# A change to a kernel

A Trainium2 kernel in Tile for eight cores. Each change is traced through the code before it is run; then its result is given, and at the end why.

## The inputs

From the reference program:

~~~python
D_MODEL = 1024
BATCH = 1
SEQ = 512
DEPTH = 2
HEAD_DIM = 64
ROPE_THETA = 10000.0
GRID_W = 64
EPS = 1e-6
NEG_INF = -1e30
A_HEADS = 8
A_KV_HEADS = 2
A_BLOCK = 128
LRU_WIDTH = 512
LRU_BLOCKS = 8
LRU_BLOCK_W = LRU_WIDTH // LRU_BLOCKS
LRU_C = 8.0
CONV_W = 4
CONV_LEFT = 2
C_HEADS = 8
C_KV_HEADS = 2
C_HALF_WINDOW = 128
C_BLOCK = 128
D_PATTERNS = ((128, 1), (512, 4), (2048, 16))
D_GROUPS = 3
D_HEADS = 4
D_BLOCK = 64
N_BRANCH = 4
MLP_HIDDEN = 4 * D_MODEL
IN_SIZES = (
    A_HEADS * HEAD_DIM, A_KV_HEADS * HEAD_DIM, A_KV_HEADS * HEAD_DIM,
    LRU_WIDTH, LRU_WIDTH,
    C_HEADS * HEAD_DIM, C_KV_HEADS * HEAD_DIM, C_KV_HEADS * HEAD_DIM,
    D_GROUPS * D_HEADS * HEAD_DIM, D_GROUPS * D_HEADS * HEAD_DIM, D_GROUPS * D_HEADS * HEAD_DIM,
    N_BRANCH * D_MODEL,
)
N_IN = sum(IN_SIZES)
kernel_name = "hybrid_parallel_gated_encoder"
_drawn_inputs = setup_float32
def setup_float32(seed: int = 0) -> dict:
    key = jax.random.key(0)
    ks = jax.random.split(key, 20)
    f32 = jnp.float32
    def nrm(k, shape, scale):
        return jax.random.normal(k, shape, f32) * scale
    a0 = jax.random.uniform(ks[9], (DEPTH, 2, LRU_WIDTH), f32, 0.9, 0.999)
    p = a0 ** (1.0 / LRU_C)
    lru_lambda = jnp.log(p) - jnp.log1p(-p)
    return {
        "x": nrm(ks[0], (BATCH, SEQ, D_MODEL), 1.0),
        "norm_mix_g": 1.0 + nrm(ks[1], (DEPTH, D_MODEL), 0.02),
        "w_in": nrm(ks[2], (DEPTH, D_MODEL, N_IN), D_MODEL ** -0.5),
        "gate_bias": nrm(ks[3], (DEPTH, N_BRANCH, D_MODEL), 0.02),
        "qk_norm_g": 1.0 + nrm(ks[4], (DEPTH, 2, HEAD_DIM), 0.02),
        "conv_w": nrm(ks[5], (DEPTH, CONV_W, LRU_WIDTH), CONV_W ** -0.5),
        "conv_b": nrm(ks[6], (DEPTH, LRU_WIDTH), 0.02),
        "lru_gate_w": nrm(ks[7], (DEPTH, 2, 2, LRU_BLOCKS, LRU_BLOCK_W, LRU_BLOCK_W), LRU_BLOCK_W ** -0.5),
        "lru_gate_b": nrm(ks[8], (DEPTH, 2, 2, LRU_WIDTH), 0.02),
        "lru_lambda": lru_lambda,
        "sink_logit": nrm(ks[10], (DEPTH, C_HEADS), 1.0),
        "w_proj_a": nrm(ks[11], (DEPTH, A_HEADS * HEAD_DIM, D_MODEL), (A_HEADS * HEAD_DIM) ** -0.5),
        "w_proj_b": nrm(ks[12], (DEPTH, LRU_WIDTH, D_MODEL), LRU_WIDTH ** -0.5),
        "w_proj_c": nrm(ks[13], (DEPTH, C_HEADS * HEAD_DIM, D_MODEL), (C_HEADS * HEAD_DIM) ** -0.5),
        "w_proj_d": nrm(ks[14], (DEPTH, D_HEADS * HEAD_DIM, D_MODEL), (D_HEADS * HEAD_DIM) ** -0.5),
        "w_out": nrm(ks[15], (DEPTH, D_MODEL, D_MODEL), D_MODEL ** -0.5),
        "norm_mlp_g": 1.0 + nrm(ks[16], (DEPTH, D_MODEL), 0.02),
        "w_mlp1": nrm(ks[17], (DEPTH, D_MODEL, MLP_HIDDEN), D_MODEL ** -0.5),
        "w_mlp2": nrm(ks[18], (DEPTH, MLP_HIDDEN, D_MODEL), MLP_HIDDEN ** -0.5),
        "norm_final_g": 1.0 + nrm(ks[19], (D_MODEL,), 0.02),
    }
def setup_float32(seed=0):
    import zlib
    import numpy as np
    out = dict(_drawn_inputs(seed))
    spreads = {}
    factors = {'gate_bias': 8.0,
     'qk_norm_g': 8.0,
     'lru_gate_b': 8.0,
     'sink_logit': 8.0,
     'norm_final_g': 2.871}
    for name, (base, spread) in spreads.items():
        noise = np.random.default_rng([zlib.crc32(name.encode()), seed]).standard_normal(out[name].shape)
        drawn = base * np.exp(spread * noise) if base else spread * noise
        out[name] = __import__('jax').numpy.asarray(drawn.astype(out[name].dtype))
    for name, factor in factors.items():
        out[name] = (out[name] * factor).astype(out[name].dtype)
    return out
def setup_inputs():
    return {k: jnp.asarray(v).astype(jnp.bfloat16) for k, v in setup_float32(0).items()}
~~~

## The kernel

This version passes the check below. Parts that the changes do not touch are left out, as marked.

~~~python
import numpy as np
import ml_dtypes
import concourse.bass as bass
from concourse import mybir
BF = mybir.dt.bfloat16
F32 = mybir.dt.float32
ALU = mybir.AluOpType
AF = mybir.ActivationFunctionType
AX = mybir.AxisListType
GROUPS = [list(range(8))]
CORES = ("core_a", "core_b", "hbm")
NEG = -1e30
# ... lines 13 to 37 left out
def _tables():
    t = np.arange(512)
    rc, rs = _rope(t // 64, 32)
    cc, cs = _rope(t % 64, 32)
    sc, ss = _rope(t, 64)
# ... lines 43 to 56 left out
        pc, ps = s_c[:, tt], s_s[:, tt]
# ... lines 58 to 71 left out
    i2 = np.zeros((128, 128))
    i2[:64, 64:] = np.eye(64)
    i2[64:, 64:] = np.eye(64)
    pair = np.kron(np.ones((2, 2)), np.eye(64))
    blk = np.kron(eye2, np.ones((64, 64)))
# ... lines 77 to 89 stand in the diff
        for b in range(2):
            tq = 4 * i + 2 * b + p
            rows.append(neg(np.abs(tq[:, None] - t[None, :]) <= 64))
        m0.append(np.stack(rows, 1))
    out["mask_0"] = np.stack(m0, 0)
    dd = i[:, None] - i[None, :]
# ... lines 96 to 98 left out
def kernel(tc, ins, outs):
# ... lines 100 to 102 left out
    V, S, G, T = nc.vector, nc.scalar, nc.gpsimd, nc.tensor
    tabs = {}
    for k, v in _tables().items():
        dt = np.float32 if k == "tab_a" else ml_dtypes.bfloat16
        tabs[k] = nc.inline_tensor(np.ascontiguousarray(v.astype(dt)), name=k)
    cpool = tc.tile_pool(name="const", bufs=1)
    wpool = tc.tile_pool(name="weights", bufs=1)
# ... lines 110 to 116 stand in the diff
            return pm.tile(list(shape), dt, name=name, tag="mm")
        def big():
            return pb.tile([128, 2, 512], F32, name="sbig", tag="sbig")
        def at(shape, dt, name, tag=None, bufs=None):
            return ap.tile(list(shape), dt, name=name, tag=tag or name, **({"bufs": bufs} if bufs else {}))
        def dep(later, first):
            tc.add_manual_dep(later.ins, first.ins.name, mybir.DependencyInfo(
                mybir.DependencyClass.Sync, mybir.DependencyReason.DATA), reason="pace loads")
        xres = ct([128, 512], F32, "xres")
        x16 = at([128, 512], BF, "x16", tag="mg")
# ... lines 127 to 129 left out
        S.dma_start(out=mats[:], in_=tabs["mats"][:, :, :])
        gmix = ct([128, 2, 512], BF, "gmix")
# ... lines 132 to 134 left out
        ident, _, blk, i2, _, r_s = (mats[:, j, :] for j in range(6))
        W = []
        w_in = ins["w_in"]
        for l in range(2):
            W.append({
                "in": wp.tile([128, 8, 1600], BF, name=f"win{l}"),
                "ab": wp.tile([128, 8, 128], BF, name=f"wab{l}"),
                "cd": wp.tile([128, 8, 128], BF, name=f"wcd{l}"),
            })
        hd, kv, dh, gd = pid * 64, (pid // 4) * 64, (pid // 2) * 64, pid * 128
# ... lines 145 to 157 stand in the diff
            wv = w_in[l].rearrange("(k p) c -> p k c", p=128)
            for dst, n, base, step in WIN[a:b]:
                pend.append((W[l]["in"][:, :, dst:dst + n], wv[:, :, bass.ds(step + base, n)]))
# ... lines 161 to 164 left out
        def queue_rest(l):
            wo = wp.tile([128, 8, 1024], BF, name="wo", tag="wo")
            w1 = wp.tile([128, 8, 512], BF, name="w1", tag="w1")
            w2 = wp.tile([128, 4, 1024], BF, name="w2", tag="w2")
            for t, nm, step in ((wo, "w_out", 2), (w1, "w_mlp1", 4), (w2, "w_mlp2", 2)):
                src = ins[nm][l].rearrange("(k p) c -> p k c", p=128)
                for k in range(0, t.shape[1], step):
                    pend.append((t[:, k:k + step, :], src[:, k:k + step, :]))
            W[l].update(wo=wo, w1=w1, w2=w2)
        def load(n, after=None):
            for j in range(min(n, len(pend))):
                dst, src = pend.pop(0)
                d = nc.sync.dma_start(out=dst, in_=src)
                if after is not None and j == 0:
                    dep(d, after)
# ... lines 180 to 185 left out
        vec = ct([128, NVEC], F32, "vec")
        def vload(key, off, n, src, lo=0, hi=128):
            r0 = VEC[key] + off
# ... lines 189 to 196 stand in the diff
        vload("convb", 0, 2, ins["conv_b"][:, :], 64, 128)
        for l in range(2):
            for d in range(2):
                vload("lgb", 2 * l, 2, ins["lru_gate_b"][l, d], 64 * d, 64 * d + 64)
# ... lines 201 to 240 stand in the diff
            t = ct([128, 1], F32, name)
            V.memset(t[:], val)
# ... lines 243 to 246 left out
        xpad = ct([64, 516], BF, "xpad")
# ... lines 248 to 250 left out
        sink = ct([128, 2], F32, "sink")
        lgbh = ct([128, 4], F32, "lgbh")
        gbh = ct([128, 8], F32, "gbh")
        sp4 = ct([128, 2], F32, "sp4")
        sp4n = ct([128, 2], F32, "sp4n")
        dg = ct([64, 2, 4, 128], BF, "dg")
        convw, convb, qkg = vecs("convw", 8), vecs("convb", 2), vecs("qkg", 2)
# ... lines 258 to 279 left out
        def exchange(dst_all, parts):
            with tc.collective(replica_groups=GROUPS, shared_outs=dst_all, sems=len(parts)) as cc:
                incs = []
                for j, (dst, src, kw) in enumerate(parts):
# ... lines 284 to 289 stand in the diff
        KO = [(c, i, 4 * (i // 2) + 2 * c + i % 2) for c in range(2) for i in range(4)]
        def sumsq(x, parts):
            ssq = at([128, 2], F32, "ssq")
            for c, sl in enumerate(parts):
# ... lines 294 to 308 left out
            return t[:, 2 * c:2 * c + 2, :].rearrange("p q (h t) -> p h q t", h=2)
        def mix_gather(l, x):
# ... lines 311 to 316 stand in the diff
            for q in range(4):
                T.matmul(pt[:, q, :], xg[:, 128 * q:128 * q + 128], dr[:], start=True, stop=True)
# ... lines 319 to 321 left out
            hl = at([128, 2, 4, 8, 64], BF, "hnlo", tag="b1")
            def v4(t):
                return t.rearrange("p (h q) t -> p h q t", h=2)
            mark = V.tensor_copy(v4(hi[0][:]), hq(pt, 0))
# ... lines 326 to 331 stand in the diff
                (hl[:].rearrange("p c k r t -> p (c k) r t"), lo[:].rearrange("p c k t -> p (c k) t"), lf)])
            f = [t[:].rearrange("p k r t -> p k (r t)") for t in hn]
            g = [hl[:, c].rearrange("p k r t -> p k (r t)") for c in range(2)]
            return f, g, mark
        def mlp_gather(l):
# ... lines 337 to 340 left out
            hn = [at([128, 4, 8, 64], BF, f"hn{c}") for c in range(2)]
            g = vecs("gnorm", 16).rearrange("p (l h q) -> p l h q", l=2, h=2)[:, l]
            for c in range(2):
# ... lines 344 to 350 stand in the diff
            return [t[:].rearrange("p k r t -> p k (r t)") for t in hn], r2
        ACT_ONLY = {mybir.EngineType.Activation}
        L, R = slice(0, 64), slice(64, 128)
        def layer(l, x):
# ... lines 355 to 363 stand in the diff
            def proj(c0, n, name, src=None):
                ps = mm((n, 512), F32, name)
                for c, i, k in KO:
                    T.matmul(ps[:], win[:, k, c0:c0 + n], hn[c][:, i, :], start=(c == 0 and i == 0), stop=(c == 1 and i == 3))
                return ps
            def proj_par(c0, n, name):
                ps = mm((n, 256), F32, name)
                for c, i, k in KO:
# ... lines 372 to 382 stand in the diff
            y2 = at([128, 512], BF, "y2")
            gy = y2
# ... lines 385 to 400 stand in the diff
                T.matmul(psg[:], gw[:, l, g].rearrange("p d e -> p (d e)"), xc[0:64, :], start=True, stop=True)
# ... lines 402 to 465 stand in the diff
                return t
            def recip_diag(ls, n, name):
                ri = at([128, n], F32, name + "r")
                V.reciprocal(ri[:], ls[:])
                d = at([128, n, 128], BF, name)
# ... lines 471 to 478 stand in the diff
            sc = []
            for n2 in range(2):
                base = 128 * n2
                sp = big()
# ... lines 483 to 566 stand in the diff
            for b in range(2):
# ... lines 568 to 573 stand in the diff
            for b in range(2):
                bs = slice(128 * b, 128 * b + 128)
                for g in range(2):
                    gs = slice(64 * g, 64 * g + 64)
                    T.matmul(s1[:, g, bs], q12[gs, bs], k12[gs, bs], start=False, stop=(b == 1))
# ... lines 579 to 589 stand in the diff
                for kb in range(4):
                    T.matmul(pt[:, kb, :], pa[:, n, 128 * kb:128 * kb + 128], da[:, n, :], start=True, stop=True)
                if n % 2:
# ... lines 593 to 609 stand in the diff
                for kb in range(4):
# ... lines 611 to 620 stand in the diff
                    T.matmul(pod[R, b, :], v12[:, b, 64 * g:64 * g + 64], pd1[:, b, g, :], start=(g == 0), stop=False)
                for kb in range(4):
# ... lines 623 to 638 stand in the diff
                ps = {b: mm(name="pj") for b in pairs}
                for r in range(8):
                    for b in pairs:
                        wt, yt = (wab, yab) if b < 2 else (wcd, ycd)
                        s = (L, R, L, R)[b]
                        if b < 3:
                            T.matmul(ps[b][:], wt[s, r, :], yt[s, r, :], start=(r == 0), stop=(r == 7))
                        elif r < 4:
                            mv = yt[s, 2 * r:2 * r + 2, 0:256].rearrange("p q (b i) -> p i b q", b=2)
# ... lines 648 to 661 stand in the diff
            pso = mm(name="pso")
            wo = W[l]["wo"]
            for r in range(8):
# ... lines 665 to 670 stand in the diff
            pm1 = [mm(name="m1") for _ in range(4)]
# ... lines 672 to 683 left out
            for c in range(2):
                ms, mrv = msb[:, c], mrb[:, c]
                for s2 in range(4):
# ... lines 687 to 693 left out
                    if s2 % 2:
                        mark = V.tensor_copy(ms[:, 2 * s2:2 * s2 + 2, :], ps[:])
                    else:
                        mark = S.activation(ms[:, 2 * s2:2 * s2 + 2, :], ps[:], AF.Copy)
                    pace(1, mark)
# ... lines 699 to 715 stand in the diff
            q = nc.sync if h == 0 else nc.scalar
            q.dma_start(out=out_dram[0].rearrange("(r t) d -> t r d", r=8)[:, :, 512 * h:512 * h + 512],
                        in_=allo[64 * h:64 * h + 64, :, :])
~~~

## The check

Each version is built for the chip and then run in the instruction-level simulator with its race detector on. The run must end, and the outputs must be finite and agree with the reference within bounds. A version can fail by a data race, a semaphore race, a deadlock, NaN or inf, wrong values, a read of memory that it has not written, or a refusal by the build. The simulator fills memory that was never written with NaN and refuses most reads of bytes that still belong to an earlier tile. Tile gives a tile its slot at its first write; tiles of one tag take their slots in the order in which the code first writes them, while other ready work may be reordered; a deadlock over slots is found when the kernel is built. The race detector takes semaphore waits and drains, with what follows from them, as order. Queue order serves between TensorE's matmuls and transposes, except in the row-tile case below; on another engine it does not order a compute instruction's write after an earlier compute instruction's read, whatever the distance. It also counts as data races, when nothing orders them, two engines on one PSUM bank and 32-partition quadrant, reads included; two matmuls from different row tiles of one tiling mode into one bank and quadrant; and two Pool instructions in which different Q7 cores both read or both write the same 16 partitions, the cores being counted from each operand's start partition. A wait on an engine's compute instruction covers its earlier compute instructions. Most reads of SBUF or PSUM bytes last written under another tensor's name are refused, padding included.

## Change 1, to the kernel above

~~~diff
--- before.py
+++ after.py
@@ -77,13 +77,7 @@
     out["mats"] = np.stack([np.eye(128), pair / 1024, blk, i2, np.kron(eye2, rot("a")), np.kron(eye2, rot("s"))], 1)
     def neg(valid):
         return np.where(valid, 0.0, NEG)
-    mc = []
-    for n in range(4):
-        base = 0 if n < 2 else 128
-        q = 128 * n + i[:, None]
-        k = base + np.arange(384)[None, :]
-        mc.append(neg(np.abs(q - k) <= 128))
-    out["mask_c"] = np.stack(mc, 1)
+    out["mask_c"] = neg(np.abs(i[:, None] - np.arange(640)[None, :] + 256) <= 128)
     m0 = []
     for p in range(2):
         rows = []
@@ -110,7 +104,9 @@
     apool = tc.tile_pool(name="acts", bufs=1)
     pmm = tc.tile_pool(name="pmm", bufs=4, space=bass.MemoryType.PSUM)
     pbig = tc.tile_pool(name="pbig", bufs=2, space=bass.MemoryType.PSUM)
-    with cpool as cp, wpool as wp, apool as ap, pmm as pm, pbig as pb:
+    E = mybir.EngineType
+    order = tc.manual_schedule(engines={E.SP, E.Activation, E.PE, E.DVE})
+    with cpool as cp, wpool as wp, apool as ap, pmm as pm, pbig as pb, order:
         def ct(shape, dt, name):
             return cp.tile(list(shape), dt, name=name)
         def mm(shape=(128, 512), dt=F32, name="mm"):
@@ -145,13 +141,13 @@
         GATE = [(1088 + 128 * b, 128, 4864 + 1024 * b, gd) for b in range(4)]
         WIN = [
             (256, 64, 768, hd), (320, 64, 1280, hd),
+            (128, 64, 1792, hd), (192, 64, 2304, kv),
             (0, 64, 0, hd), (64, 64, 512, kv), GATE[0],
-            (128, 64, 1792, hd), (192, 64, 2304, kv),
+            (640, 64, 3328, dh),
             (384, 64, 640, kv), (448, 64, 2432, kv), (512, 64, 4096, dh),
-            (576, 64, 2560, dh), (640, 64, 3328, dh), GATE[1],
-            (704, 64, 2816, dh), (768, 64, 3072, dh),
+            (576, 64, 2560, dh), (704, 64, 2816, dh), (768, 64, 3072, dh),
             (832, 64, 3584, dh), (896, 64, 3840, dh),
-            (960, 64, 4352, dh), (1024, 64, 4608, dh), GATE[2], GATE[3],
+            (960, 64, 4352, dh), (1024, 64, 4608, dh), GATE[1], GATE[2], GATE[3],
         ]
         pend = []
         def queue_in(l, a=0, b=None):
@@ -189,8 +185,7 @@
             pend.append((vraw[r0:r0 + n, lo:hi], src))
         def vecs(key, n):
             return vec[:, VEC[key]:VEC[key] + n]
-        queue_in(0, 0, 4)
-        load(3)
+        queue_in(0, 0, 2)
         vload("qkg", 0, 2, ins["qk_norm_g"].rearrange("l j d -> l (j d)"))
         vload("convw", 0, 8, ins["conv_w"].rearrange("l j c -> (l j) c"), 0, 64)
         vload("convb", 0, 2, ins["conv_b"][:, :], 0, 64)
@@ -201,40 +196,36 @@
         vload("lam", 0, 2, ins["lru_lambda"].rearrange("l d c -> l (d c)"))
         vload("gbias", 0, 8, ins["gate_bias"].rearrange("l b c -> (l b) c"))
         vload("gnorm", 0, 16, ins["norm_mlp_g"].rearrange("l (k c) -> (l k) c", c=128))
+        queue_in(0, 2, 7)
+        load(18)
         gw = ct([64, 2, 2, 2, 64], BF, "gw")
         tab_a = ct([128, 2, 512], F32, "tab_a")
-        for l in range(2):
-            for d in range(2):
-                pend.append((gw[:, l, :, d, :], ins["lru_gate_w"][l, d, :, 0].rearrange("g c e -> c g e")))
-            if l == 0:
-                queue_in(0, 4, 5)
-                pend.append((tab_a[:], tabs["tab_a"][:, :, :]))
         tab_c = ct([128, 2, 512], BF, "tab_c")
         tk0 = ct([64, 2, 512], BF, "tk0")
         par = pid % 2
         td = ct([128, 4, 256], BF, "td")
-        mskc = ct([128, 4, 384], BF, "mskc")
+        mskc = ct([128, 640], BF, "mskc")
         msk0 = ct([128, 2, 512], BF, "msk0")
         msk12 = ct([128, 4, 128], BF, "msk12")
         sinkr = ct([128, 2], BF, "sinkr")
-        gfin16 = ct([128, 512], BF, "gfin16")
-        queue_in(0, 5, 7)
         pend.append((tab_c[:], tabs["tab_c"][:, :, :]))
-        queue_in(0, 7, 12)
+        for l in range(2):
+            for d in range(2):
+                pend.append((gw[:, l, :, d, :], ins["lru_gate_w"][l, d, :, 0].rearrange("g c e -> c g e")))
+        pend.append((tab_a[:], tabs["tab_a"][:, :, :]))
+        queue_in(0, 7, 8)
+        pend.append((mskc[:], tabs["mask_c"][:, :]))
+        queue_in(0, 8, 11)
         pend.append((tk0[:], tabs["tab_k0"][:, :, :]))
         pend.append((sinkr[:], ins["sink_logit"].rearrange("l o -> o l").broadcast_to([128, 2])))
         pend.append((td[:], tabs["tab_d"][bass.ds(par, 1)].rearrange("o p a t -> p (o a) t")))
-        queue_in(0, 12, 13)
-        pend.append((mskc[:], tabs["mask_c"][:, :, :]))
-        queue_in(0, 13, 19)
+        queue_in(0, 11, 18)
         pend.append((msk0[:], tabs["mask_0"][bass.ds(par, 1)].rearrange("o p b t -> p (o b) t")))
         pend.append((msk12[:], tabs["mask_12"][:, :, :]))
-        queue_in(0, 19, 21)
+        queue_in(0, 18)
+        phase1 = len(pend)
         queue_proj(0)
         queue_rest(0)
-        for h in range(2):
-            pend.append((gfin16[64 * h:64 * h + 64, :],
-                         ins["norm_final_g"][512 * h:512 * h + 512].unsqueeze(0).broadcast_to([64, 512])))
         queue_in(1)
         queue_proj(1)
         def col(val, name):
@@ -284,6 +275,10 @@
                     incs.append(cc.remote_dma_broadcast_einops(dst, src, remote_sem=cc.sems[j], **kw))
                 for j, (dst, src, kw) in enumerate(parts):
                     cc.wait_inc(cc.sems[j], incs[j], acquire=[dst])
+        def warm(n):
+            ps = mm(name="warm")
+            for _ in range(n):
+                T.matmul(ps[:], ident, gmix[:, 0, :], start=True, stop=True)
         REP = dict(repeat="R p f -> S p R f")
         REPK = dict(repeat="R p k t -> S p k R t")
         HALF = (slice(0, 256), slice(256, 512))
@@ -311,6 +306,7 @@
             xg = at([128, 512], F32, "xg", tag="qs")
             V.tensor_tensor(xg[:], x[:], gmix[:, l, :], op=ALU.mult)
             r = rstd_of(x)
+            warm(8)
             dr = at([128, 128], F32, "dr")
             V.tensor_scalar(dr[:], ident32[:], r[:], None, op0=ALU.mult)
             pt = mm((128, 4, 128), F32, "pt")
@@ -326,6 +322,7 @@
             S.activation(v4(hi[1][:]), hq(pt, 1), AF.Copy)
             for c in range(2):
                 V.tensor_tensor(v4(lo[:, c]), hq(pt, c), v4(hi[c][:]), op=ALU.subtract)
+            warm(12)
             lf = dict(repeat="R p c t -> S p c R t")
             exchange([hn[0][:], hn[1][:], hl[:]], [
                 (hn[0][:], hi[0][:], REPK), (hn[1][:], hi[1][:], REPK),
@@ -344,7 +341,9 @@
                 V.tensor_tensor(hi[c][:].rearrange("p (h q) t -> p h q t", h=2), hq(pt, c),
                                 g[:, :, 2 * c:2 * c + 2].unsqueeze(3).broadcast_to([128, 2, 2, 64]), op=ALU.mult)
             exchange([hn[0][:], hn[1][:]], [(hn[c][:], hi[c][:], REPK) for c in range(2)])
+            warm(4)
             ps = sumsq(xres, HALF)
+            warm(8)
             r2 = at([128, 1], F32, "rstd2")
             V.tensor_scalar(r2[:], ps[:], EPS, None, op0=ALU.add)
             V.reciprocal(r2[:], r2[:])
@@ -355,9 +354,8 @@
             win, wab, wcd = W[l]["in"], W[l]["ab"], W[l]["cd"]
             hn, hl, mark = mix_gather(l, x)
             if l == 0:
-                load(12, mark)
+                load(phase1, mark)
                 derive()
-                load(8)
                 V.tensor_copy(xres[:], x16[:])
             def pace(n, ins_):
                 load(n, ins_)
@@ -372,11 +370,16 @@
                     mv = hn[c][:, i, :].rearrange("p (i b q) -> p q b i", b=2, q=2)[:, bass.ds(ppar, 1)].rearrange("p q b i -> p (q b) i")
                     T.matmul(ps[:], win[:, k, c0:c0 + n], mv, start=(c == 0 and i == 0), stop=(c == 1 and i == 3))
                 return ps
-            gt = at([128, 4, 512], BF, "gt")
-            def gate(b):
-                ps = proj(1088 + 128 * b, 128, "gps")
-                return S.activation(gt[:, b, :], ps[:], AF.Tanh, scale=0.5, bias=gbh[:, 4 * l + b:4 * l + b + 1])
-            bxy = proj(256, 128, "bxy")
+            def accum(ps, c0, src, cs, first, last, n=128):
+                for c in cs:
+                    for i in range(4):
+                        k = 4 * (i // 2) + 2 * c + i % 2
+                        T.matmul(ps[:], win[:, k, c0:c0 + n], src[c][:, i, :], start=(first and c == 0 and i == 0), stop=(last and c == 1 and i == 3))
+            bxy, qkc = mm(name="bxy"), mm(name="qkc")
+            accum(bxy, 256, hn, (0,), True, False)
+            accum(qkc, 128, hn, (0,), True, False)
+            accum(bxy, 256, hn, (1,), False, True)
+            accum(qkc, 128, hn, (1,), False, True)
             S.activation(xpad[:, 2:514], bxy[0:64, :], AF.Copy)
             yv = at([128, 512], BF, "yv")
             S.activation(yv[R, :], bxy[R, :], AF.Copy)
@@ -385,16 +388,36 @@
             G.tensor_tensor(y2[R], yv[R], yv[R], op=ALU.mult)
             G.tensor_scalar(y2[R], y2[R], 0.044715, 1.0, op0=ALU.mult, op1=ALU.add)
             G.tensor_tensor(y2[R], y2[R], yv[R], op=ALU.mult)
+            def rope(ps, cs, sn, outs_):
+                n, f = ps.shape[0], ps.shape[1]
+                t = at([n, f], BF, "re", bufs=2)
+                S.activation(t[:], ps[:], AF.Copy)
+                a1 = at([n, f], BF, "rope1", bufs=2)
+                G.tensor_tensor(a1[:], t[:], cs, op=ALU.mult)
+                def turn():
+                    pr = mm((n, f), F32, "rot")
+                    T.matmul(pr[:], r_s[0:n, 0:n], t[:], start=True, stop=True)
+                    def fin():
+                        a2_ = at([n, f], BF, "rope2")
+                        V.tensor_tensor(a2_[:], pr[:], sn, op=ALU.mult)
+                        res = []
+                        for nm, sl in outs_:
+                            o = at([sl.stop - sl.start, f], BF, nm)
+                            V.tensor_tensor(o[:], a1[sl, :], a2_[sl, :], op=ALU.add)
+                            res.append(o)
+                        return res
+                    return fin
+                return turn
+            psc = mm(name="conv")
+            for t in range(4):
+                T.matmul(psc[:], dg[:, l, t, :], xpad[:, t:t + 512], start=(t == 0), stop=(t == 3))
+            turn = rope(qkc, tab_c[:, 0, :], tab_c[:, 1, :], [("qc", L), ("kc", R)])
+            xc = at([128, 512], BF, "xc")
+            S.activation(xc[:], psc[:], AF.Identity, bias=convb[:, l:l + 1])
+            fin = turn()
             psa = mm(name="qka")
-            for j, h in enumerate((hn, hl)):
-                if j == 1:
-                    psc = mm(name="conv")
-                    for t in range(4):
-                        T.matmul(psc[:], dg[:, l, t, :], xpad[:, t:t + 512], start=(t == 0), stop=(t == 3))
-                    xc = at([128, 512], BF, "xc")
-                    S.activation(xc[:], psc[:], AF.Identity, bias=convb[:, l:l + 1])
-                for c, i, k in KO:
-                    T.matmul(psa[:], win[:, k, 0:128], h[c][:, i, :], start=(j == 0 and c == 0 and i == 0), stop=(j == 1 and c == 1 and i == 3))
+            accum(psa, 0, hn, (0, 1), True, False)
+            qc, kc = fin()
             th = []
             for g in range(2):
                 psg = mm(name="lg")
@@ -402,64 +425,39 @@
                 tg = at([128, 512], F32, f"tg{g}")
                 S.activation(tg[:], psg[:], AF.Tanh, scale=0.5, bias=lgbh[:, 2 * l + g:2 * l + g + 1])
                 th.append(tg)
+            accum(psa, 0, hl, (0, 1), False, True)
+            sq = at([128, 512], BF, "sq")
+            S.activation(sq[:], psa[:], AF.Square)
+            qs = at([128, 512], F32, "qs")
+            S.activation(qs[:], psa[:], AF.Copy, scale=qkg[:, l:l + 1])
             a = at([128, 512], F32, "lru_a")
             S.activation(a[:], th[0][:], AF.Exp, scale=sp4n[:, l:l + 1], bias=sp4n[:, l:l + 1])
-            sq = at([128, 512], BF, "sq")
-            S.activation(sq[:], psa[:], AF.Square)
+            ty = at([128, 512], F32, "lru_t")
+            mark = S.activation(ty[:], th[0][:], AF.Tanh, scale=sp4[:, l:l + 1], bias=sp4[:, l:l + 1])
+            pace(0, mark)
+            S.activation(y2[R], y2[R], AF.Tanh, scale=0.7978845608028654)
+            g0 = mm(name="gps")
+            accum(g0, 1088, hn, (0, 1), True, True)
             pss = mm(name="pss")
             T.matmul(pss[:], blk, sq[:], start=True, stop=True)
-            qs = at([128, 512], F32, "qs")
-            S.activation(qs[:], psa[:], AF.Copy, scale=qkg[:, l:l + 1])
-            ty = at([128, 512], F32, "lru_t")
-            S.activation(ty[:], th[0][:], AF.Tanh, scale=sp4[:, l:l + 1], bias=sp4[:, l:l + 1])
-            mark = S.activation(y2[R], y2[R], AF.Tanh, scale=0.7978845608028654)
-            pace(4, mark)
             prt = mm(name="rota")
             T.matmul(prt[:], ra[:], qs[:], start=True, stop=True)
+            gt = at([128, 4, 512], BF, "gt")
+            def gate_act(b, ps):
+                return S.activation(gt[:, b, :], ps, AF.Tanh, scale=0.5, bias=gbh[:, 4 * l + b:4 * l + b + 1])
+            pace(3, gate_act(0, g0[:]))
             t1 = at([128, 512], F32, "t1")
             G.tensor_tensor(t1[:], qs[:], tab_a[:, 0, :], op=ALU.mult)
-            mark = gate(0)
-            pace(3, mark)
+            V.scalar_tensor_tensor(gy[R], y2[R], 1.0, yv[R], op0=ALU.add, op1=ALU.mult)
             V.tensor_tensor(qs[:], prt[:], tab_a[:, 1, :], op=ALU.mult)
             V.tensor_tensor(t1[:], t1[:], qs[:], op=ALU.add)
+            a2 = at([128, 512], F32, "lru_a2", tag="tg0")
+            G.tensor_tensor(a2[:], a[:], a[:], op=ALU.mult)
             rs = at([128, 512], F32, "rs")
             S.activation(rs[:], pss[:], AF.Ln, scale=1.0 / 64, bias=epsc[:])
             S.activation(rs[:], rs[:], AF.Exp, scale=-0.5)
-            V.tensor_tensor(t1[:], t1[:], rs[:], op=ALU.mult)
-            def rope(ps, cs, sn, outs_):
-                n, f = ps.shape[0], ps.shape[1]
-                t = at([n, f], BF, "re", bufs=2)
-                S.activation(t[:], ps[:], AF.Copy)
-                pr = mm((n, f), F32, "rot")
-                T.matmul(pr[:], r_s[0:n, 0:n], t[:], start=True, stop=True)
-                a1 = at([n, f], BF, "rope1")
-                a2_ = at([n, f], BF, "rope2")
-                G.tensor_tensor(a1[:], t[:], cs, op=ALU.mult)
-                V.tensor_tensor(a2_[:], pr[:], sn, op=ALU.mult)
-                res = []
-                for nm, sl, plo in outs_:
-                    w = sl.stop - sl.start
-                    o = at([plo + w, f], BF, nm)
-                    V.tensor_tensor(o[plo:plo + w, :], a1[sl, :], a2_[sl, :], op=ALU.add)
-                    res.append(o)
-                return res
-            qc, kc = rope(proj(128, 128, "qkc"), tab_c[:, 0, :], tab_c[:, 1, :], [("qc", L, 0), ("kc", R, 0)])
-            vs = at([128, 4, 3, 64], BF, "vs")
-            for n in range(4):
-                ps = mm((128, 192), F32, "vps")
-                for c, i, k in KO:
-                    T.matmul(ps[:], hn[c][:, i, 128 * n:128 * n + 128], win[:, k, 384:576], start=(c == 0 and i == 0), stop=(c == 1 and i == 3))
-                mark = S.activation(vs[:, n].rearrange("p b e -> p (b e)"), ps[:], AF.Copy)
-                pace(1, mark)
-            qa = at([128, 512], BF, "qa")
-            ka = at([128, 512], BF, "ka")
-            kl = at([64, 512], BF, "kl")
-            S.activation(ka[R], t1[R], AF.Copy)
-            mark = S.activation(qa[L], t1[L], AF.Copy)
-            pace(3, mark)
-            V.tensor_tensor(kl[:], t1[R], ka[R], op=ALU.subtract)
-            V.tensor_tensor(qa[R], t1[L], qa[L], op=ALU.subtract)
-            G.tensor_copy(ka[L], ka[R])
+            if l == 0:
+                V.tensor_copy(sink[:], sinkr[:])
             def negmax(mx, n, name):
                 t = at([128, n], F32, name)
                 V.tensor_scalar(t[:], mx[:], -1.0, None, op0=ALU.mult)
@@ -471,8 +469,6 @@
                 for j in range(n):
                     V.tensor_scalar(d[:, j, :], ident, ri[:, j:j + 1], None, op0=ALU.mult)
                 return d
-            if l == 0:
-                V.tensor_copy(sink[:], sinkr[:])
             mcx = at([128, 4], F32, "mcx")
             pc = at([128, 4, 384], BF, "pc")
             lc = at([128, 4], F32, "lc")
@@ -483,84 +479,112 @@
                 sc.append(sp)
                 for u_ in range(2):
                     n = 2 * n2 + u_
-                    T.matmul(sp[:, u_, 0:384], ident, mskc[:, n, :], start=True, stop=False)
+                    mo = (256, 128, 128, 0)[n]
+                    T.matmul(sp[:, u_, 0:384], ident, mskc[:, mo:mo + 384], start=True, stop=False)
                     T.matmul(sp[:, u_, 0:384], qc[:, 128 * n:128 * n + 128], kc[:, base:base + 384], start=False, stop=True)
                 V.tensor_reduce(mcx[:, 2 * n2:2 * n2 + 2], sp[:, :, 0:384], axis=AX.X, op=ALU.max)
             V.tensor_scalar(mcx[:], mcx[:], sink[:, l:l + 1], None, op0=ALU.max)
             nmc = negmax(mcx, 4, "nmc")
-            (k0,) = rope(proj(640, 64, "k0ps"), tk0[:, 0, :], tk0[:, 1, :], [("k0", L, 0)])
+            V.tensor_tensor(t1[:], t1[:], rs[:], op=ALU.mult)
+            k0p = proj(640, 64, "k0ps")
+            vs = at([128, 4, 3, 64], BF, "vs")
+            def values(n2):
+                ps = mm((128, 2, 192), F32, "vps")
+                for u_ in range(2):
+                    n = 2 * n2 + u_
+                    for c, i, k in KO:
+                        T.matmul(ps[:, u_, :], hn[c][:, i, 128 * n:128 * n + 128], win[:, k, 384:576], start=(c == 0 and i == 0), stop=(c == 1 and i == 3))
+                return S.activation(vs[:, 2 * n2:2 * n2 + 2].rearrange("p n b e -> p n (b e)"), ps[:], AF.Copy)
             es = at([128, 4], F32, "es")
             S.activation(es[:], nmc[:], AF.Exp, bias=sink[:, l:l + 1])
-            for n in range(4):
-                mark = S.activation(pc[:, n, :], sc[n // 2][:, n % 2, 0:384], AF.Exp, bias=nmc[:, n:n + 1], accum_out=lc[:, n:n + 1])
-                if n % 2:
-                    pace(2, mark)
+            def exp_c(n):
+                return S.activation(pc[:, n, :], sc[n // 2][:, n % 2, 0:384], AF.Exp, bias=nmc[:, n:n + 1], accum_out=lc[:, n:n + 1])
+            exp_c(0)
+            mark = exp_c(1)
+            qa = at([128, 512], BF, "qa")
+            ka = at([128, 512], BF, "ka")
+            kl = at([64, 512], BF, "kl")
+            S.activation(ka[R], t1[R], AF.Copy)
+            S.activation(qa[L], t1[L], AF.Copy)
+            G.tensor_copy(ka[L], ka[R])
+            V.tensor_tensor(kl[:], t1[R], ka[R], op=ALU.subtract)
+            V.tensor_tensor(qa[R], t1[L], qa[L], op=ALU.subtract)
+            pace(2, mark)
+            exp_c(2)
+            exp_c(3)
+            turn = rope(k0p, tk0[:, 0, :], tk0[:, 1, :], [("k0", L)])
+            pace(3, values(0))
+            fin = turn()
+            pace(2, values(1))
+            (k0,) = fin()
+            V.scalar_tensor_tensor(a2[:], a2[:], 1.0, ty[:], op0=ALU.add, op1=ALU.mult)
             V.tensor_tensor(lc[:], lc[:], es[:], op=ALU.add)
+            dc = recip_diag(lc, 4, "dc")
             ma = at([128, 4], F32, "ma")
+            nma = at([128, 4], F32, "nma")
             pa = at([128, 4, 512], BF, "pa")
             la = at([128, 4], F32, "la")
             sa = []
             for n2 in range(2):
                 sp = big()
                 sa.append(sp)
+                h2_ = slice(2 * n2, 2 * n2 + 2)
                 for u_ in range(2):
                     ns = slice(256 * n2 + 128 * u_, 256 * n2 + 128 * u_ + 128)
                     T.matmul(sp[:, u_, :], qa[:, ns], ka[:], start=True, stop=False)
                     T.matmul(sp[:, u_, :], qa[L, ns], kl[:], start=False, stop=True)
-                V.tensor_reduce(ma[:, 2 * n2:2 * n2 + 2], sp[:], axis=AX.X, op=ALU.max)
-            nma = negmax(ma, 4, "nma")
-            a2 = at([128, 512], F32, "lru_a2", tag="tg0")
-            V.tensor_tensor(a2[:], a[:], a[:], op=ALU.mult)
-            V.scalar_tensor_tensor(a2[:], a2[:], 1.0, ty[:], op0=ALU.add, op1=ALU.mult)
-            V.scalar_tensor_tensor(gy[R], y2[R], 1.0, yv[R], op0=ALU.add, op1=ALU.mult)
+                V.tensor_reduce(ma[:, h2_], sp[:], axis=AX.X, op=ALU.max)
+                V.tensor_scalar(nma[:, h2_], ma[:, h2_], -1.0, None, op0=ALU.mult)
+            turn = rope(proj_par(576, 64, "q0ps"), td[L, 0, :], td[L, 1, :], [("q0", L)])
+            B_ = slice(0, 128)
+            q12p = proj_par(704, 128, "q12ps")
+            (q0,) = turn()()
             S.activation(a2[:], a2[:], AF.Ln, bias=tiny[:])
             sr = at([128, 512], BF, "sr", tag="lru_t")
             S.activation(sr[:], a2[:], AF.Exp, scale=0.5, bias=lnhalf[:])
-            (q0,) = rope(proj_par(576, 64, "q0ps"), td[L, 0, :], td[L, 1, :], [("q0", L, 0)])
-            B_ = slice(0, 128)
-            (q12,) = rope(proj_par(704, 128, "q12ps"), td[:, 0, :], td[:, 1, :], [("q12", B_, 0)])
-            (k12,) = rope(proj_par(832, 128, "k12ps"), td[:, 2, :], td[:, 3, :], [("k12", B_, 0)])
+            xs = at([128, 512], BF, "xs")
+            G.tensor_tensor(xs[:], xc[:], sr[:], op=ALU.mult)
+            turn = rope(q12p, td[:, 0, :], td[:, 1, :], [("q12", B_)])
+            k12p = proj_par(832, 128, "k12ps")
+            (q12,) = turn()()
+            def exp_a(n):
+                return S.activation(pa[:, n, :], sa[n // 2][:, n % 2, :], AF.Exp, bias=nma[:, n:n + 1], accum_out=la[:, n:n + 1])
+            exp_a(0)
+            mark = exp_a(1)
+            pace(3, mark)
+            turn = rope(k12p, td[:, 2, :], td[:, 3, :], [("k12", B_)])
+            vtp = proj_par(960, 128, "vtps")
+            (k12,) = turn()()
             vt = at([128, 256], BF, "vt")
-            S.activation(vt[:], proj_par(960, 128, "vtps")[:], AF.Copy)
+            S.activation(vt[:], vtp[:], AF.Copy)
+            exp_a(2)
+            pace(3, exp_a(3))
+            pct = at([128, 4, 3, 128], BF, "pct")
+            poc = mm((64, 512), F32, "poc")
+            def kbs_of(n):
+                return [kb for kb in (n - 1, n, n + 1) if 0 <= kb < 4]
+            def turn_c(n):
+                base = 0 if n < 2 else 1
+                m = len(kbs_of(n))
+                pt = mm((128, 3, 128), F32, "ptp")
+                for j, kb in enumerate(kbs_of(n)):
+                    o = 128 * (kb - base)
+                    T.matmul(pt[:, j, :], pc[:, n, o:o + 128], dc[:, n, :], start=True, stop=True)
+                if n % 2:
+                    V.tensor_copy(pct[:, n, 0:m], pt[:, 0:m])
+                else:
+                    S.activation(pct[:, n, 0:m], pt[:, 0:m], AF.Copy)
+            def val_c(n):
+                kbs = kbs_of(n)
+                for j, kb in enumerate(kbs):
+                    T.matmul(poc[:, 128 * n:128 * n + 128], vs[:, kb, 1, :], pct[:, n, j, :], start=(j == 0), stop=(j == len(kbs) - 1))
+            turn_c(0)
+            turn_c(1)
             v12 = at([128, 2, 128], BF, "v12")
             ps = mm((128, 2, 128), BF, "v12ps")
             for b in range(2):
                 T.transpose(ps[:, b, :], vt[:, 128 * b:128 * b + 128], ident)
             V.tensor_copy(v12[:], ps[:])
-            for n in range(4):
-                mark = S.activation(pa[:, n, :], sa[n // 2][:, n % 2, :], AF.Exp, bias=nma[:, n:n + 1], accum_out=la[:, n:n + 1])
-                if n % 2:
-                    pace(3, mark)
-            dc = recip_diag(lc, 4, "dc")
-            pct = at([128, 4, 3, 128], BF, "pct")
-            poc = mm((64, 512), F32, "poc")
-            for n in range(4):
-                kbs = [kb for kb in (n - 1, n, n + 1) if 0 <= kb < 4]
-                base = 0 if n < 2 else 1
-                pt = mm((128, 3, 128), F32, "ptp")
-                for j, kb in enumerate(kbs):
-                    o = 128 * (kb - base)
-                    T.matmul(pt[:, j, :], pc[:, n, o:o + 128], dc[:, n, :], start=True, stop=True)
-                m = len(kbs)
-                if n % 2:
-                    V.tensor_copy(pct[:, n, 0:m], pt[:, 0:m])
-                else:
-                    S.activation(pct[:, n, 0:m], pt[:, 0:m], AF.Copy)
-                for j, kb in enumerate(kbs):
-                    T.matmul(poc[:, 128 * n:128 * n + 128], vs[:, kb, 1, :], pct[:, n, j, :], start=(j == 0), stop=(j == m - 1))
-            yc = at([64, 512], BF, "yc")
-            V.tensor_copy(yc[:], poc[:])
-            u = th[1]
-            xs = at([128, 512], BF, "xs")
-            G.tensor_tensor(xs[:], xc[:], sr[:], op=ALU.mult)
-            V.scalar_tensor_tensor(u[:], th[1][:], 1.0, xs[:], op0=ALU.add, op1=ALU.mult)
-            h = at([128, 512], BF, "lru_h", tag="xs")
-            V.tensor_tensor_scan(h[0:64, :], a[0:64, :], u[0:64, :], 0.0, op0=ALU.mult, op1=ALU.add)
-            V.tensor_tensor_scan(h[64:128, ::-1], a[64:128, ::-1], u[64:128, ::-1], 0.0, op0=ALU.mult, op1=ALU.add)
-            psh = mm(name="hsum")
-            T.matmul(psh[R, :], i2[:, R], h[:], start=True, stop=True)
-            yb = at([128, 512], BF, "yb")
-            V.scalar_tensor_tensor(yb[R, :], psh[R, :], 0.5, gy[R, :], op0=ALU.mult, op1=ALU.mult)
             md = at([128, 2], F32, "md")
             md2 = at([128, 2], F32, "md2")
             s0 = big()
@@ -568,6 +592,10 @@
                 T.matmul(s0[:, b, :], ident, msk0[:, b, :], start=True, stop=False)
                 T.matmul(s0[:, b, :], q0[:, 128 * b:128 * b + 128], k0[:], start=False, stop=True)
             V.tensor_reduce(md[:], s0[:], axis=AX.X, op=ALU.max)
+            val_c(0)
+            turn_c(2)
+            val_c(1)
+            turn_c(3)
             s1 = big()
             for g in range(2):
                 T.matmul(s1[:, g, 0:256], ident, msk12[:, 2 * g:2 * g + 2, :], start=True, stop=False)
@@ -579,11 +607,19 @@
             V.tensor_reduce(md2[:], s1[:, :, 0:256].rearrange("p g (b i) -> p b g i", b=2), axis=AX.XY, op=ALU.max)
             V.tensor_tensor(md[:], md[:], md2[:], op=ALU.max)
             nmd = negmax(md, 2, "nmd")
+            da = recip_diag(la, 4, "da")
+            val_c(2)
+            val_c(3)
             ld = at([128, 2], F32, "ld")
             ld2 = at([128, 2], F32, "ld2")
             p0 = at([128, 2, 512], BF, "p0", tag="pc")
             p12 = at([128, 2, 2, 128], BF, "p12")
-            da = recip_diag(la, 4, "da")
+            for b in range(2):
+                S.activation(p0[:, b, :], s0[:, b, :], AF.Exp, bias=nmd[:, b:b + 1], accum_out=ld[:, b:b + 1])
+                mark = S.activation(p12[:, b], s1[:, :, 128 * b:128 * b + 128], AF.Exp, bias=nmd[:, b:b + 1], accum_out=ld2[:, b:b + 1])
+            pace(2, mark)
+            yc = at([64, 512], BF, "yc")
+            V.tensor_copy(yc[:], poc[:])
             pat = at([128, 4, 4, 128], BF, "pat")
             for n in range(4):
                 pt = mm((128, 4, 128), F32, "ptp")
@@ -593,17 +629,19 @@
                     V.tensor_copy(pat[:, n], pt[:])
                 else:
                     S.activation(pat[:, n], pt[:], AF.Copy)
+            u = th[1]
+            V.scalar_tensor_tensor(u[:], th[1][:], 1.0, xs[:], op0=ALU.add, op1=ALU.mult)
+            V.tensor_tensor(ld[:], ld[:], ld2[:], op=ALU.add)
+            dd = recip_diag(ld, 2, "dd")
+            h = at([128, 512], BF, "lru_h", tag="xs")
+            V.tensor_tensor_scan(h[0:64, :], a[0:64, :], u[0:64, :], 0.0, op0=ALU.mult, op1=ALU.add)
+            gA = big()
+            def gate_mm(b, ps):
+                for c, i, k in KO:
+                    T.matmul(ps, win[:, k, 1088 + 128 * b:1216 + 128 * b], hn[c][:, i, :], start=(c == 0 and i == 0), stop=(c == 1 and i == 3))
             poa = mm((64, 512), F32, "poa")
             for kb in range(4):
                 T.matmul(poa[:], vs[:, kb, 0, :], pat[:, :, kb, :], start=(kb == 0), stop=(kb == 3))
-            ya = at([64, 512], BF, "ya")
-            V.tensor_copy(ya[:], poa[:])
-            for b in range(2):
-                mark = S.activation(p0[:, b, :], s0[:, b, :], AF.Exp, bias=nmd[:, b:b + 1], accum_out=ld[:, b:b + 1])
-                S.activation(p12[:, b], s1[:, :, 128 * b:128 * b + 128], AF.Exp, bias=nmd[:, b:b + 1], accum_out=ld2[:, b:b + 1])
-                pace(3, mark)
-            V.tensor_tensor(ld[:], ld[:], ld2[:], op=ALU.add)
-            dd = recip_diag(ld, 2, "dd")
             pt0 = mm((128, 4, 2, 64), F32, "ptp")
             pt1 = mm((128, 2, 2, 128), F32, "ptp")
             for b in range(2):
@@ -611,10 +649,14 @@
                     T.matmul(pt0[:, kb, b, :], p0[:, b, 128 * kb:128 * kb + 128], dd[:, b, I0[kb]:I0[kb] + 64], start=True, stop=True)
                 for g in range(2):
                     T.matmul(pt1[:, b, g, :], p12[:, b, g, :], dd[:, b, :], start=True, stop=True)
+            ya = at([64, 512], BF, "ya")
+            S.activation(ya[:], poa[:], AF.Copy)
             pd0 = at([128, 4, 2, 64], BF, "pd0")
             S.activation(pd0[:], pt0[:], AF.Copy)
             pd1 = at([128, 2, 2, 128], BF, "pd1")
             V.tensor_copy(pd1[:], pt1[:])
+            V.tensor_tensor_scan(h[64:128, ::-1], a[64:128, ::-1], u[64:128, ::-1], 0.0, op0=ALU.mult, op1=ALU.add)
+            gate_mm(1, gA[:, 0, :])
             pod = mm((128, 2, 128), F32, "pod")
             for b in range(2):
                 for g in range(2):
@@ -623,16 +665,23 @@
                     T.matmul(pod[R, b, I0[kb]:I0[kb] + 64], vs[:, kb, 2, :], pd0[:, kb, b, :], start=False, stop=(kb == 3))
             yd = at([128, 256], BF, "yd", tag="vt")
             V.tensor_copy(yd[R, :], pod[R].rearrange("p b i -> p (b i)"))
-            for b in range(1, 4):
-                mark = gate(b)
-                pace(2, mark)
+            psh = mm(name="hsum")
+            T.matmul(psh[R, :], i2[:, R], h[:], start=True, stop=True)
+            yb = at([128, 512], BF, "yb")
+            V.scalar_tensor_tensor(yb[R, :], psh[R, :], 0.5, gy[R, :], op0=ALU.mult, op1=ALU.mult)
+            gate_mm(2, gA[:, 1, :])
+            gB = mm(name="gps")
+            gate_mm(3, gB[:])
+            pace(2, gate_act(1, gA[:, 0, :]))
+            pace(2, gate_act(2, gA[:, 1, :]))
+            pace(2, gate_act(3, gB[:]))
             yab = at([128, 8, 512], BF, "yab", tag="b1")
             ycd = at([128, 8, 512], BF, "ycd", tag="b2")
             exchange([yab[:], ycd[:]], [
+                (ycd[L], yc[:], REP),
+                (yab[L], ya[:], REP),
+                (ycd[R, :, 0:256], yd[R, :], REP),
                 (yab[R], yb[R, :], REP),
-                (yab[L], ya[:], REP),
-                (ycd[L], yc[:], REP),
-                (ycd[R, :, 0:256], yd[R, :], REP),
             ])
             mt = at([128, 4, 512], BF, "mt", tag="pa")
             def merge(pairs):
@@ -648,14 +697,15 @@
                             T.matmul(ps[b][:], wt[s, r, :], mv, start=(r == 0), stop=(r == 3))
                 for b in pairs:
                     V.scalar_tensor_tensor(mt[:, b, :], gt[:, b, :], 1.0, ps[b][:], op0=ALU.add, op1=ALU.mult)
-            merge((1, 0))
-            merge((2,))
-            merge((3,))
             m01 = at([128, 512], F32, "m01", tag="rs")
-            V.tensor_tensor(m01[:], mt[:, 0, :], mt[:, 1, :], op=ALU.add)
-            V.tensor_tensor(m01[:], m01[:], mt[:, 2, :], op=ALU.add)
+            merge((2, 3))
+            G.tensor_tensor(m01[:], mt[:, 2, :], mt[:, 3, :], op=ALU.add)
+            merge((0,))
+            V.tensor_tensor(m01[:], m01[:], mt[:, 0, :], op=ALU.add)
+            merge((1,))
+            warm(10)
             mg = at([128, 512], BF, "mg")
-            V.tensor_tensor(mg[:], m01[:], mt[:, 3, :], op=ALU.add)
+            V.tensor_tensor(mg[:], m01[:], mt[:, 1, :], op=ALU.add)
             mr = at([128, 8, 64], BF, "mr")
             a2a = dict(rearrange="R p S f -> S p R f")
             exchange([mr[:]], [(mr[:], mg[:].rearrange("p (s f) -> p s f", s=8), a2a)])
@@ -665,6 +715,13 @@
                 for hh in range(2):
                     T.matmul(pso[64 * hh:64 * hh + 64, :], mr[:, r, :], wo[:, r, 512 * hh:512 * hh + 512], start=(r == 0), stop=(r == 7))
             V.scalar_tensor_tensor(xres[:], pso[:], 0.5, xres[:], op0=ALU.mult, op1=ALU.add)
+            if l == 1:
+                load(100)
+                gfin16 = at([128, 512], BF, "gfin16", tag="kl")
+                W[1]["gfin"] = gfin16
+                for h in range(2):
+                    nc.sync.dma_start(out=gfin16[64 * h:64 * h + 64, :],
+                                      in_=ins["norm_final_g"][512 * h:512 * h + 512].unsqueeze(0).broadcast_to([64, 512]))
             h2, r2 = mlp_gather(l)
             w1, w2 = W[l]["w1"], W[l]["w2"]
             hid = at([128, 4, 512], BF, "hid", tag="pat")
@@ -699,17 +756,17 @@
                 parts.append((mrv, ms, a2a))
             exchange([p[0] for p in parts], parts)
             for c in range(2):
+                warm(8 if c == 0 else 4)
                 psx = mm((128, 256), F32, "psx")
                 for r in range(8):
                     T.matmul(psx[:], ident, parts[c][0][:, r, :], start=(r == 0), stop=(r == 7))
                 V.scalar_tensor_tensor(xres[:, HALF[c]], psx[:], r2[:], xres[:, HALF[c]], op0=ALU.mult, op1=ALU.add)
         layer(0, x16)
-        load(100)
         queue_rest(1)
         layer(1, xres)
         r = rstd_of(xres)
         fin = at([128, 512], BF, "fin", tag="mg")
-        V.scalar_tensor_tensor(fin[:], xres[:], r[:], gfin16[:], op0=ALU.mult, op1=ALU.mult)
+        V.scalar_tensor_tensor(fin[:], xres[:], r[:], W[1]["gfin"][:], op0=ALU.mult, op1=ALU.mult)
         allo = at([128, 8, 512], BF, "allo", tag="b1")
         exchange([allo[:]], [(allo[:], fin[:], REP)])
         for h in range(2):
~~~

### Trace

1. Hunks in order.
 - `mask_c` becomes a [128,640] band.
 - `tc.manual_schedule` fixes the order on SP, Activation, PE and DVE.
 - `WIN` is reordered. The first loads become `load(18)`; `mskc` is [128,640]; `gfin16` leaves the constants; `phase1` counts the rest.
 - `warm(n)` writes one "mm" bank and is called in the gathers, the merge and the MLP tail.
 - `load(phase1, mark)` replaces 12+8.
 - `accum` splits bxy, qkc and psa. `rope` gets `turn`/`fin`, with "rope1" at bufs=2.
 - Branch work is reordered; `values` packs two blocks in one bank; `poc` is interleaved; gates 1 and 2 use the "sbig" tile gA.
 - The parts of the exchange and the merge are reordered; `m01` starts on Pool.
 - `gfin16` takes tag "kl" in layer 1; the `load(100)` between layers goes.

2. Mask: is the shift right? The old entry needs |128n+i-base-kk| <= 128. The new one gives |i-(mo+kk)+256|, so mo = 256-(128n-base). n=0 gives 256; n=1 gives 128; n=2 with base 128 gives 128; n=3 gives 0. `(256, 128, 128, 0)[n]` agrees, and 256+384 = 640 stays inside.

3. First loads: `queue_in(0, 0, 2)` gives 2. The vloads are qkg 1, convw 1, convb 2, lgb 4, lam 1, gbias 1, gnorm 1 = 11. `queue_in(0, 2, 7)` gives 5. The sum is 18, so `load(18)` empties the list and every raw vector is loaded before `derive()`. `phase1 = len(pend)` then covers tab_c, gw, tab_a, WIN 7 to 20, the masks and sinkr. All are issued before the first projection of layer 0. WIN still has 21 entries, with the same columns and bases.

4. Can layer 1 read weights whose load is not yet emitted, now that `load(100)` is gone? `queue_proj` is left out; let it append P items. After phase 1 the list holds P, 8 from `queue_rest(0)` (4+2+2), 21 and P.
 Paces before the merge: 0, 3, 2, 3, 2, 3, 3, 2, 2, 2, 2 = 24. The MLP adds 2*4 + 1*8 = 16, so layer 0 loads up to 40. With P=4 the list is 37 long: 40 reaches all 21 win1 items.
 In layer 1, `pace(3, gate_act(0, g0[:]))` would take any item left over first, long before `gate_mm(3, gB[:])`. Before any pace that brings a load, layer 1 reads items 0 to 6, needing P+15 <= 40. wab and wcd of layer 1, then wo, need 2P+33 <= 64 by the merge and pso, so P up to 15 serves. Four left-out lines that fill two tiles hardly append more.
 In layer 0, wab and wo need P+4 of 24. w1 and w2 need P+8 of 24 before the MLP. This holds.

5. Fixed order with four "mm" banks: does a first write wait for a reader that stands later in the code? Live tiles at each first write, with bytes claimed at first write:
 - mix_gather: the sumsq tile, read before `warm(8)`, then warm (no reader), pt, warm. pt's readers stand before `warm(12)`.
 - bxy, qkc, then conv: bxy's two readers precede conv. At "rot", qkc has been read by `re` and xc stands before `fin = turn()`. At psa: rot is live. At lg: psa is live, and rot was read at `qc, kc = fin()`.
 - g0, pss, prt: three, with psa already read. g0 is read by `gate_act(0)`, prt by V, pss by Ln, all before k0ps.
 - k0ps is read in `rope`; vps, rot, vps follow, so two are live.
 - q0ps, q12ps, rot; then k12ps, rot; then vtps, rot: at most two.
 - poc is first written at `val_c(0)`, after the two ptp and v12ps. ptp for n=2 and 3 are each copied at once; poc is read by yc before the pat loop.
 - poa, pt0, pt1 are three live; pod's first write comes after ya, pd0, pd1. Then psh and gB.
 - merge((2,3)) holds two. In mlp_gather the sumsq tile stays across `warm(8)`: two. The four m1 tiles come after r2 has read it.
 The maximum never exceeds four in code order, and every wait points backward.

6. "sbig", two slots: the sc pair is consumed by exp_c 0 to 3 before sa is written. sa is consumed by exp_a 0 to 3 before s0. s0 and s1 are read by the p0 and p12 exponentials before `gate_mm(1, gA[:, 0, :])`. No cycle.

7. SBUF tags at bufs=1. a2 on "tg0": th[0]'s two readers stand earlier. sr on "lru_t": the `scalar_tensor_tensor` that reads ty precedes it. h on "xs": u has consumed xs first. p0 on "pc": `turn_c(3)` is before the exponentials. yd on "vt": the transposes are before. m01 on "rs": t1's product is before. gfin16 on "kl": the score matmuls of layer 1 precede, and both DMAs fill all 128 partitions before `fin` reads.

8. PSUM accumulation. vps: 2*192*4 = 1536 bytes, one bank. Group u_=1 starts after u_=0 has ended, and the Trainium skill's PSUM page says `first_mm` clears bits and not data, so finished sums survive. poc: each 128-column group ends before the next starts. psa is split by lg matmuls into other banks, so its second half with `first=False` accumulates. bxy and qkc start only in c=0 and stop only in c=1.

9. Bank conflicts: do ACT and DVE meet? sc, sa, s0 and s1 are reduced by V, then read by S through nmc, nma or nmd, which depend on the reduce. sa's second half is another tile. gA uses two banks, one per gate. Tile's same-bank tracking orders the rest.

10. Warm: ident and `gmix[:, 0, :]`, a [128,512] bf16 operand, into one fp32 bank. gmix's load is in left-out lines, but mix_gather multiplies by it before the first warm. Nothing reads the output, so NaN cannot spread.

11. Pool: are the new operands legal? `a1` takes t (SBUF copy) and a table; a2, xs and m01 are SBUF, so the Trainium skill's ban on PSUM for this engine is kept. Could core mapping clash? y2[R] and yv[R] always start at 64 on Pool; t, a1, a2, xs, t1 and m01 start at 0. `G.tensor_copy(ka[L], ka[R])` reads 64 up and writes 0 up, with no other Pool access to ka. The two mappings do meet on the 16-partition groups from 64 up, whatever the bytes, so those Pool pairs need an order between them, here left to Tile.

12. Values: the y2 tanh and gy formula is kept; (a²+1)*ty, sr and xs are kept; u and the two scans are the same, now split, with hsum after both. The merge sums four terms in another order, in F32. `dc` comes after lc+es. `sink` is copied before mcx's max. DVE input pairs start at equal partitions, as in `a1[sl, :], a2_[sl, :]`.

13. Exchange: the four parts keep distinct regions and each its own `cc.sems[j]` on every core, so reordering moves no wait onto another's increment. hl on "b1" is last read by psa's second accum, before yab. The ready signalling inside `tc.collective` is not shown.

14. Weighing: no fault found. The riskiest access is layer 1's win, closed by the count 40; next is the bank count under fixed order, closed by step 5. Left-out lines and `manual_schedule` itself leave some doubt. A pass is forecast.

Verdict before the run: it passes the check (chance of passing: 82 in 100).

### Result

The version passed the check.

## Why change 1 passed

A near version read memory that it had not written, or went out of bounds:

~~~text
concourse.bass_interp.WorkerFailure: Worker process crashed during simulation: 1 (exit code 1), 2 (exit code 1), 3 (exit code 1), 4 (exit code 1), 5 (exit code 1), 6 (exit code 1), 7 (exit code 1), 8 (exit code 1)
Worker 1 raised RuntimeError: Attempt to read data for sbuf tensor tab_c_143 (id: 22) accessed memory that's uninitialized
(The other workers' errors are in this exception's `raised`, and on stderr.)
~~~

From that version to this one (the hunks that bear on the fault; 5 others are left out):

~~~diff
--- before.py
+++ after.py
@@ -190,6 +186,5 @@
         def vecs(key, n):
             return vec[:, VEC[key]:VEC[key] + n]
-        queue_in(0, 0, 4)
-        load(3)
+        queue_in(0, 0, 2)
         vload("qkg", 0, 2, ins["qk_norm_g"].rearrange("l j d -> l (j d)"))
         vload("convw", 0, 8, ins["conv_w"].rearrange("l j c -> (l j) c"), 0, 64)
@@ -202,32 +197,32 @@
         vload("gbias", 0, 8, ins["gate_bias"].rearrange("l b c -> (l b) c"))
         vload("gnorm", 0, 16, ins["norm_mlp_g"].rearrange("l (k c) -> (l k) c", c=128))
+        queue_in(0, 2, 7)
+        load(18)
         gw = ct([64, 2, 2, 2, 64], BF, "gw")
         tab_a = ct([128, 2, 512], F32, "tab_a")
-        for l in range(2):
-            for d in range(2):
-                pend.append((gw[:, l, :, d, :], ins["lru_gate_w"][l, d, :, 0].rearrange("g c e -> c g e")))
-            if l == 0:
-                queue_in(0, 4, 5)
-                pend.append((tab_a[:], tabs["tab_a"][:, :, :]))
         tab_c = ct([128, 2, 512], BF, "tab_c")
         tk0 = ct([64, 2, 512], BF, "tk0")
         par = pid % 2
         td = ct([128, 4, 256], BF, "td")
-        mskc = ct([128, 4, 384], BF, "mskc")
+        mskc = ct([128, 640], BF, "mskc")
         msk0 = ct([128, 2, 512], BF, "msk0")
         msk12 = ct([128, 4, 128], BF, "msk12")
         sinkr = ct([128, 2], BF, "sinkr")
-        queue_in(0, 5, 7)
         pend.append((tab_c[:], tabs["tab_c"][:, :, :]))
-        queue_in(0, 7, 12)
+        for l in range(2):
+            for d in range(2):
+                pend.append((gw[:, l, :, d, :], ins["lru_gate_w"][l, d, :, 0].rearrange("g c e -> c g e")))
+        pend.append((tab_a[:], tabs["tab_a"][:, :, :]))
+        queue_in(0, 7, 8)
+        pend.append((mskc[:], tabs["mask_c"][:, :]))
+        queue_in(0, 8, 11)
         pend.append((tk0[:], tabs["tab_k0"][:, :, :]))
         pend.append((sinkr[:], ins["sink_logit"].rearrange("l o -> o l").broadcast_to([128, 2])))
         pend.append((td[:], tabs["tab_d"][bass.ds(par, 1)].rearrange("o p a t -> p (o a) t")))
-        queue_in(0, 12, 13)
-        pend.append((mskc[:], tabs["mask_c"][:, :, :]))
-        queue_in(0, 13, 19)
+        queue_in(0, 11, 18)
         pend.append((msk0[:], tabs["mask_0"][bass.ds(par, 1)].rearrange("o p b t -> p (o b) t")))
         pend.append((msk12[:], tabs["mask_12"][:, :, :]))
-        queue_in(0, 19, 21)
+        queue_in(0, 18)
+        phase1 = len(pend)
         queue_proj(0)
         queue_rest(0)
@@ -360,7 +355,6 @@
             hn, hl, mark = mix_gather(l, x)
             if l == 0:
-                load(12, mark)
+                load(phase1, mark)
                 derive()
-                load(8)
                 V.tensor_copy(xres[:], x16[:])
             def pace(n, ins_):
@@ -441,5 +435,5 @@
             ty = at([128, 512], F32, "lru_t")
             mark = S.activation(ty[:], th[0][:], AF.Tanh, scale=sp4[:, l:l + 1], bias=sp4[:, l:l + 1])
-            pace(4, mark)
+            pace(0, mark)
             S.activation(y2[R], y2[R], AF.Tanh, scale=0.7978845608028654)
             g0 = mm(name="gps")
~~~

The place that the near version broke is the load order. A load becomes an instruction only when `load` pops it from `pend`, so a tile read in code emitted before that pop is unwritten. The code gives this rule, and the message shows its result.

The near version has the same early `rope(qkc, tab_c[:, 0, :], ...)`, since the hunks that bear on the fault leave those lines alone. Before that point it emitted `load(3)`, `load(12, mark)` and `load(8)`. The first left one `WIN` entry. The second took it and the 11 vector loads. The third took two `gw` pieces, one `WIN` entry, `tab_a`, two more `gw` pieces and two `WIN` entries: exactly 8. `tab_c` stood next, for `pace(4, mark)`, which comes after `ty`, behind the rope. Hence "sbuf tensor tab_c_143 ... uninitialized"; the message names no instruction, and the likely reader is the Pool multiply into `a1`.

Here `load(18)` empties the list, `tab_c` is queued first, and `load(phase1, mark)` emits every phase 1 load before any projection, so `pace(0, mark)` need bring nothing. In the kernel before the change, the qkc rope stood after `pace(4, mark)`, whose first item was `tab_c`.

The trace in hindsight. Step 3 decided it: 2+11+5 = 18 empties the list, and `phase1` covers `tab_c` before the first projection. The near version's failure is what that step excludes. Recounted: the mask offsets, the 21 `WIN` entries, 24+16 = 40 paced loads, all 21 layer 1 weights at four projection loads, and 1536 bytes for `vps`. Step 4 rested on a guess for the left-out `queue_proj`, step 10 on left-out lines for `gmix`, and step 13 on ready signalling that is not shown. The pass settles these for the simulator, along with the doubt about `manual_schedule`; a chip was not run.

To carry over. When compute is moved ahead of paced loads taken from a queue, count the items popped before each table's first read and check that the table is among them.
